# A change to a kernel

A Trainium2 kernel in raw Bass. Each change is traced through the code before it is run; then its result is given, and at the end why.

## The inputs

From the reference program:

~~~python
D_MODEL = 1024
BATCH = 1
SEQ = 512
DEPTH = 2
D_CONV = D_MODEL
CONV_WIDTH = 3
RET_HEADS = 4
RET_QK_DIM = 128
RET_V_DIM = 256
RET_QK = RET_HEADS * RET_QK_DIM
RET_V = RET_HEADS * RET_V_DIM
CHUNK = 128
ROPE_BASE = 10000.0
D_FF = 4 * D_MODEL
EPS = 1e-6
MAX_START = 1024
IN_SIZES = (D_CONV, D_CONV, D_CONV, RET_QK, RET_QK, RET_V, RET_V, D_MODEL, D_MODEL)
D_IN = 3 * D_CONV + 2 * RET_QK + 2 * RET_V + 2 * D_MODEL
DEPTH_2 = 1
GRID_W = 64
CTX_LEN = 256
N_MIXERS = 2
N_MOD = 6
NORM_EPS = 1e-6
NA_HEADS = 16
NA_HEAD_DIM = D_MODEL // NA_HEADS
NA_WIN_H = 8
NA_WIN_W = 16
HY_FILTER_WIDTH = 64
HY_EMB_DIM = 33
HY_BANDS = (HY_EMB_DIM - 1) // 2
HY_SHORT_WIDTH = 3
HY_DECAY_TARGET = 1e-2
HY_SHORT_DECAY_PCT = 0.3
HY_LONG_DECAY_PCT = 1.5
D_FF_2 = 2816
FFN_CONV_WIDTH = 3
_drawn_inputs = setup_inputs
def setup_inputs(seed=0):
    out = dict(first_inputs(seed))
    for name, value in second_inputs(seed + 1).items():
        if name != "x":
            out[name + "_2"] = value
    return out
def setup_inputs(seed=0):
    import zlib
    import numpy as np
    out = dict(_drawn_inputs(seed))
    spreads = {}
    factors = {'ret_norm': 6.576,
     'norm_final': 2.727,
     'l0_norm1_2': 7.842,
     'l0_na_q_gain_2': 8.0,
     'l0_na_k_gain_2': 8.0,
     'l0_na_rpb_2': 8.0,
     'l0_ffn_conv_b_2': 31.567,
     'l0_norm2_2': 8.0}
    for name, (base, spread) in spreads.items():
        noise = np.random.default_rng([zlib.crc32(name.encode()), seed]).standard_normal(out[name].shape)
        drawn = base * np.exp(spread * noise) if base else spread * noise
        out[name] = __import__('jax').numpy.asarray(drawn.astype(out[name].dtype))
    for name, factor in factors.items():
        out[name] = (out[name] * factor).astype(out[name].dtype)
    return out
~~~

## The kernel

This version passes the check below. Parts that the changes do not touch are left out, as marked.

~~~python
from contextlib import ExitStack
import numpy as np
import concourse.bass as bass
from concourse import mybir
F32 = mybir.dt.float32
F32R = mybir.dt.float32r
I32 = mybir.dt.int32
ACT = mybir.ActivationFunctionType
ALU = mybir.AluOpType
AX_X = mybir.AxisListType.X
P = 128
D = 1024
DT = D // P
S = 512
DEPTH = 2
# ... lines 16 to 18 left out
LOW_COLS = 2 * P
# ... lines 20 to 22 left out
FF = 4 * D
FF_GROUPS = FF // D
V_WIDE = 512
# ... lines 26 to 40 left out
JOB_FF = JOB_O + O_JOBS
FF_GROUP_JOBS = 2 * DT
LAYER_JOBS = JOB_FF + FF_GROUPS * FF_GROUP_JOBS
# ... lines 44 to 50 left out
TILE_FF = TILE_H2 + DT
LAYER_TILES = TILE_FF + FF_GROUPS * DT
# ... lines 53 to 58 left out
MOD_GROUP = MOD_LAYER // FF_GROUPS
MOD_CTX = 2 * DT // FF_GROUPS
MOD_REST = MOD_GROUP - MOD_CTX
MOD_ORDER = [t for g in range(FF_GROUPS) for t in
             [g * MOD_CTX + s for s in range(MOD_CTX)] + [2 * DT + g * MOD_REST + s for s in range(MOD_REST)]]
MOD_ORDER += range(2 * DT + FF_GROUPS * MOD_REST, MOD_TILES)
CTX = 256
GRID_W, GRID_H = 64, S // 64
NH, HD = 16, 64
WIN = 16
# ... lines 69 to 79 left out
HEAD_KEYS = S + CTX
# ... lines 81 to 90 left out
FAST = ((0, 1), (0, 2), (0, 3), (1, 1), (1, 2))
FAST_JOBS = {L * LAYER_JOBS + JOB_FF + g * FF_GROUP_JOBS + 2 * j: (L, g, j)
             for L, g in FAST for j in range(DT // 2)}
PAIR_OF = {n: i for i, n in enumerate(sorted(FAST_JOBS))}
HALF_T = S // 2
HALF_K = DT // 2
T1, T2, T3, T4 = range(4)
PIECES = ("A11", "S3", "S2", "S4", "A12", "S1", "A22")
PLACE = {"A11": 0, "S3": 1, "S2": 2, "S4": 3, "A12": 4, "S1": 6, "A22": 7}
# ... lines 100 to 139 left out
def build(nc, x, ctx_in, weights, mod_weights, params, positions, decay, key_mask, rpb, block_ones, ident, out):
# ... lines 141 to 144 left out
    with ctx:
        sem = lambda name: ctx.enter_context(nc.semaphore(name))
        KB = 1024
        base = -(-nc.sbuf_base // 64) * 64
        def at(name, offset, shape, dt=F32):
# ... lines 150 to 155 left out
        A_hi, A_lo, Af, Alf = pair("A", 48 * KB)
# ... lines 157 to 174 left out
        root_of = lambda h: Alf[:, RH + h, :]
# ... lines 176 to 179 left out
        set_hi = at("set_hi", 160 * KB, [2 * RING, V_WIDE], F32R)
        set_lo = at("set_lo", 176 * KB, [2 * RING, V_WIDE], F32R)
        set_lo_f = at("set_lo_f", 176 * KB, [2 * RING, V_WIDE])
# ... lines 183 to 236 left out
        stat = at("stat", 204 * KB + 4 * PARAMS + 512 + 8 * MOD_TILES + 256, [12])
        MIN, SUM, INV, IDLE = 0, 2, 4, 6
        CTX_BANK, SUM_BANK, SCORE_BANKS, TURN_BANK, OUT_BANK = 2, 3, (4, 5), 6, 7
        ps = ctx.enter_context(nc.psum_tensor("ps", [P, 8, 512], F32))
        NORM_BANK, MOD_BANK, TOKEN_BANK = 4, 5, 6
        mod_turns = ps[:, MOD_BANK:MOD_BANK + 3, :].rearrange("p b (s n) -> p (b s) n", n=P)
        RET_BANKS, VAR_BANK = (4, 5, 1), 0
        O_BANKS = (2, 6)
# ... lines 245 to 250 stand in the diff
        w_lo_ready = sem("w_lo_ready")
        jobs_done = sem("jobs_done")
        bank_free = sem("bank_free")
        tiles_ready = sem("tiles_ready")
        ev_ready = sem("ev_ready")
        ss_ready = sem("ss_ready")
        ms_ready = sem("ms_ready")
        rt_ready = sem("rt_ready")
# ... lines 259 to 306 left out
        mod_reduced = sem("mod_reduced")
# ... lines 308 to 336 left out
        piece_summed = {piece: sem(f"{piece}_summed") for piece in ("S1", "S2", "S3", "S4")}
        piece_high = {piece: sem(f"{piece}_high") for piece in PIECES if piece != "A22"}
        piece_low = {piece: sem(f"{piece}_low") for piece in PIECES if piece != "A22"}
        piece_used = {piece: sem(f"{piece}_used") for piece in PIECES if piece != "S4"}
        first_copied = sem("first_copied")
        second_kept = sem("second_kept")
        third_kept = sem("third_kept")
        c22_added = sem("c22_added")
        c21_added = sem("c21_added")
        diff_ready = sem("diff_ready")
        diff_scaled = sem("diff_scaled")
        t_whole = sem("t_whole")
# ... lines 349 to 354 stand in the diff
        def vector(which, m=0, who=0):
            if who:
                return mod_ctx[:, (which * DT + m) * 2:(which * DT + m) * 2 + 1]
            at_tile = MOD_ORDER.index(which * DT + m)
            return mod[:, at_tile * 2:at_tile * 2 + 1]
        def all_of(which, who=0):
            if who:
                return mod_ctx[:, 2 * which * DT:2 * (which + 1) * DT].rearrange(
# ... lines 363 to 366 left out
            first = MOD_ORDER.index(which * DT)
            return mod[:, 2 * first:2 * (first + DT)].rearrange("p (g s w) -> p g s w", s=MOD_CTX, w=2)[:, :, :, 0]
        def by_tile(ap, first, count, offset=0):
            return ap[:, offset + 2 * first:offset + 2 * (first + count)].rearrange("p (s w) -> p s w", w=2)[:, :, 0]
# ... lines 371 to 382 left out
        def job_of(T, kind):
            return ATT_JOB + 3 * T + ("k", "q", "v").index(kind)
        def ctx_values(T):
            return ps[:, CTX_BANK, CTX:2 * CTX] if T else ps[:, OUT_BANK, 0:CTX]
        def ctx_sums(T):
            return ps[:, CTX_BANK, CTX:2 * CTX] if T else ps[:, SUM_BANK, 0:CTX]
        def place(piece, pair):
            return PLACE[piece] + (2 * (pair % 2) if piece == "S4" else 0)
# ... lines 391 to 396 stand in the diff
            j, i = FAST_JOBS[n][2], PAIR_OF[n]
            if j == 0:
                engine.wait_ge(jobs_done, n + place(piece, i) // 2 + 1)
            elif piece == "S4":
                engine.wait_ge(jobs_done, n + 2)
            else:
                engine.wait_ge(piece_used[piece], i)
        def head_bias(head, kind):
# ... lines 405 to 410 left out
        def _(sp):
# ... lines 412 to 421 left out
            def load_rounds(first, last):
                with sp.Fori(first, last) as i:
# ... lines 424 to 426 left out
            def load(n):
                before = n - RING
                if before - before % 2 in PAIR_OF:
                    if before % 2 == 0:
                        sp.wait_ge(w_lo_ready, before + 2)
                        sp.wait_ge(piece_summed["S1"], PAIR_OF[before] + 1)
# ... lines 433 to 437 left out
            for L, g in FAST:
# ... lines 439 to 471 left out
        def _(pool):
            def low(n, q, hi=None, lo=None, first=False):
                if hi is None:
                    hi, lo = w_hi[:, q, :], w_lo[:, q, :]
                pool.wait_ge(w_hi_ready, n + 1)
                for c in range(V_WIDE if first else 0, BLK, LOW_COLS):
                    last = nc.gpsimd.tensor_tensor(lo[:, c:c + LOW_COLS], w_raw[:, q, c:c + LOW_COLS],
                                                   hi[:, c:c + LOW_COLS].bitcast(F32), ALU.subtract)
                last.then_inc(w_lo_ready, 1)
            def low_rounds(first, last):
                with pool.Fori(first, last) as i:
                    for q in range(RING):
                        low(i * RING + q, q)
            def piece_lows(piece, n):
                i = PAIR_OF[n]
                s = place(piece, i)
                whole = raw_of(piece, n) if piece[0] == "A" else set_lo_f[:, s, :]
                if piece == "S2":
                    pool.wait_ge(piece_summed["S4"], i + 1)
                if piece == "A22":
                    pool.wait_ge(w_hi_ready, n + 2)
                else:
                    pool.wait_ge(piece_high[piece], i + 1)
                for c in range(0, V_WIDE, LOW_COLS):
                    last = nc.gpsimd.tensor_tensor(set_lo[:, s, c:c + LOW_COLS], whole[:, c:c + LOW_COLS],
                                                   set_hi[:, s, c:c + LOW_COLS].bitcast(F32), ALU.subtract)
                if piece == "A22":
# ... lines 499 to 504 stand in the diff
                core = L * LAYER_JOBS + JOB_G + EARLY_G + RING - 1
                low_rounds(L * LAYER_JOBS // RING + (L == 0), core // RING)
                for n in range(core // RING * RING, core):
                    low(n, n % RING)
                for h in range(RH):
                    pool.wait_ge(o_copied, L * RH + (h + 1))
                    nc.gpsimd.tensor_tensor(Alf[:, h, :], Alf[:, h, :], Alf[:, RH + h, :],
                                            ALU.add).then_inc(squares_added, 1)
# ... lines 513 to 515 left out
                for g in range(FF_GROUPS):
                    n = L * LAYER_JOBS + JOB_FF + g * FF_GROUP_JOBS
                    if (L, g) not in FAST:
                        continue
                    low_rounds(done, n // RING)
                    for piece in ("A11", "S2", "A12", "S4", "A22"):
                        piece_lows(piece, n)
                    for j in range(DT // 2):
                        m = n + 2 * j
                        if j + 1 < DT // 2:
# ... lines 526 to 534 stand in the diff
                if head < 2:
                    pool.wait_ge(bias_cleared, 1)
                pool.wait_ge(toep_loaded[head % 2], (head // 2 + 1) * 16)
                if head >= BIAS_SLOTS:
                    T, a = divmod(head - BIAS_SLOTS, 2)
                    pool.wait_ge(min_ready, 2 * STEPS * T + 2 * (STEPS - 1) + a + 1)
                for kind in range(3):
                    n = REAL_KEYS[kind]
                    o = (head % BIAS_SLOTS) * BIAS_LEN + kind * KEYS + REAL[kind].start
                    t = TOEPLITZ_OFF[kind]
                    last = nc.gpsimd.tensor_tensor(
                        bias[:, o:o + n], mask_sb[:, MASK_OFF[kind]:MASK_OFF[kind] + n],
                        toeplitz[:, head % 2, t:t + n], ALU.subtract)
# ... lines 548 to 565 left out
        def _(pe):
# ... lines 567 to 571 left out
            def job(n, q, hi, lo, tiles, kt=DT, bank=None):
                pe.wait_ge(w_lo_ready, n + 1)
                pe.wait_ge(bank_free, n + 1)
                for k in range(kt):
                    if tiles is not None:
                        pe.wait_ge(tiles_ready, tiles + (k + 1))
                    mm = product(ps[:, q if bank is None else bank, :], (w_hi[:, q, k * P:(k + 1) * P], w_lo[:, q, k * P:(k + 1) * P]),
                                 (hi[:, k, :], lo[:, k, :]), k == 0, k == kt - 1)
                mm.then_inc(jobs_done, 1)
            def jobs(n0, count, hi, lo, tiles, kt=DT):
                with pe.Fori(0, count // RING) as i:
                    for q in range(RING):
                        job(n0 + i * RING + q, q, hi, lo, tiles, kt)
            def quarter(piece, n, dst, B, start=False):
                i = PAIR_OF[n]
                s = place(piece, i)
# ... lines 588 to 591 left out
                for k in range(HALF_K):
                    cols = slice(k * P, (k + 1) * P)
                    mm = product(dst, (set_hi[:, s, cols], set_lo[:, s, cols]), B(k), start and k == 0, k == HALF_K - 1, True)
                if piece == "S4":
# ... lines 596 to 598 left out
            def fast_pair(n, part):
                i, q = PAIR_OF[n], n % RING
# ... lines 601 to 609 left out
                elif part == 7:
                    quarter("S3", n, c21, T(T3), start=True)
                elif part == 6:
                    pe.wait_ge(first_copied, i + 1)
                    quarter("S2", n, c12, T(T2))
                elif part == 2:
                    pe.wait_ge(first_copied, i + 1)
                    quarter("A12", n, c11, B21)
                elif part == 5:
                    pe.wait_ge(second_kept, i + 1)
                    quarter("S1", n, c12, T(T1))
                elif part == 4:
                    pe.wait_ge(third_kept, i + 1)
                    quarter("A22", n, c21, T(T4))
                else:
                    pe.wait_ge(c22_added, i + 1)
                    quarter("S4", n, c12, B22)
            def norm_sum(v, by_token=False):
                pe.wait_ge(ss_ready, v + 1)
                if by_token:
                    if v:
                        pe.wait_ge(mod_reduced, v // 2 * FF_GROUPS)
# ... lines 632 to 640 left out
            def first_products():
                pe.wait_ge(h_high, 1)
                pe.wait_ge(first_split, 1)
                for t in range(TOK):
                    nc.tensor.matmul(ps[:, t, :], H_hi[:, 0, t * P:(t + 1) * P], w_hi[:, 0, 0:V_WIDE],
                                     start=True, stop=False)
                pe.wait_ge(tiles_ready, 1)
                for t in range(TOK):
                    nc.tensor.matmul(ps[:, t, :], H_lo[:, 0, t * P:(t + 1) * P], w_hi[:, 0, 0:V_WIDE],
                                     start=False, stop=False)
                pe.wait_ge(first_low, 1)
# ... lines 652 to 665 stand in the diff
                    mm.then_inc(jobs_done, 1)
            def value_jobs(L, n0, tiles):
                pe.wait_ge(bank_free, n0 + RING)
                for i in range(V_JOBS // RING):
                    if i == 1:
                        pe.wait_ge(rt_ready, 2 * L + 1)
                        if L:
                            pe.wait_ge(mod_read, L)
                    for q in range(RING):
# ... lines 675 to 679 left out
                        elif halves:
# ... lines 681 to 683 left out
                        for kk in range(1 if halves and q == 0 else 0, V_TILES):
# ... lines 685 to 687 left out
                            pe.wait_ge(tiles_ready, tiles + (k + 1))
# ... lines 689 to 694 left out
            def attention(L, n):
# ... lines 696 to 698 left out
                def scores(u):
                    h, j = divmod(u, TOK)
                    if j == 0:
                        pe.wait_ge(tiles_ready, L * LAYER_TILES + TILE_QK + 2 * (h + 1))
# ... lines 703 to 705 left out
                    product(ps[:, RET_BANKS[u % 3], 0:S - j * P], (A_hi[:, RH + h, k_tile], A_lo[:, RH + h, k_tile]),
                            (A_hi[:, h, j * P:S], A_lo[:, h, j * P:S]), True, True).then_inc(sc_ready, 1)
# ... lines 708 to 720 left out
                def variance(h):
# ... lines 722 to 724 left out
                    nc.tensor.matmul(ps[:, VAR_BANK, :], ones[:, :], Alf[:, h, :], start=True,
# ... lines 726 to 748 left out
            for L in range(DEPTH):
# ... lines 750 to 764 left out
                            job(n + JOB_MIX + i * RING + q, q, H_hi, H_lo, tiles + TILE_H)
                        else:
                            job(n + JOB_MIX + i * RING + q, q, B_hi, B_lo, tiles + TILE_BZ)
                jobs(n + JOB_O, O_JOBS, A_hi, A_lo, tiles + TILE_MIX)
                for g in range(FF_GROUPS):
                    hi, lo = (C_hi, C_lo) if (L, g) == (DEPTH - 1, FF_GROUPS - 1) else (A_hi, A_lo)
                    ng = n + JOB_FF + g * FF_GROUP_JOBS
                    ready = tiles + TILE_FF + g * DT
# ... lines 773 to 782 stand in the diff
                            fast_pair(m, 6)
                            if j:
                                fast_pair(m - 2, 3)
                            fast_pair(m, 5 if j == DT // 2 - 1 else 2)
# ... lines 787 to 796 stand in the diff
                            job(ng + DT + m, m % RING, hi, lo, None)
                    elif g == 0:
                        job(ng, 0, H_hi, H_lo, tiles + TILE_H2)
                        norm_sum(2 * L + 1)
                        for m in range(1, DT):
                            job(ng + m, m % RING, H_hi, H_lo, tiles + TILE_H2)
                    elif L == DEPTH - 1 and g == FF_GROUPS - 1:
                        for m in range(DT):
                            job(ng + m, m % RING, H_hi, H_lo, tiles + TILE_H2)
# ... lines 806 to 809 left out
                    else:
                        jobs(ng, DT, H_hi, H_lo, tiles + TILE_H2)
                    if (L, g) not in FAST:
                        jobs(ng + DT, DT, hi, lo, ready)
                    pe.wait_ge(mod_summed, L * FF_GROUPS + g + 1)
                    if L == 0 and g == 0:
                        pe.wait_ge(ident_loaded, 16)
                    pe.wait_ge(mod_reduced, L * FF_GROUPS + g)
# ... lines 818 to 827 left out
            def dense(T, kind, first, last):
                n = job_of(T, kind)
                if first == 0:
# ... lines 831 to 837 left out
                for k in range(first, last):
                    if T == 0 and kind == "k":
                        pe.wait_ge(tiles_ready, ATT_TILE + (k + 1))
# ... lines 841 to 844 left out
            def dense_ctx(T, kind):
# ... lines 846 to 853 left out
                elif T:
# ... lines 855 to 861 left out
            def head_sums(T, kind):
# ... lines 863 to 866 left out
                elif kind == "k":
# ... lines 868 to 888 left out
            def scores(g):
# ... lines 890 to 896 left out
                first = (T % 2) * HEAD_KEYS + KEY0[i]
                for a, (l, r) in enumerate(((0, 0), (0, 1), (1, 0))):
                    for head in range(2):
                        rows = slice(HD * head, HD * head + HD)
                        mm = nc.tensor.matmul(
                            ps[:, SCORE_BANKS[head], :], (q_hi, q_lo)[l][rows, T % 2, i * P:(i + 1) * P],
                            (k_hi, k_lo)[r][rows, first:first + 2 * step].rearrange("p (a n) -> p a n", n=step)[:, :, 0:KEYS],
# ... lines 904 to 932 left out
            def output(m, first, last):
                if first == 0:
# ... lines 935 to 941 left out
                for k in range(first, last):
                    pe.wait_ge(o_split, k + 1)
                    mm = product(ps[:, m, :], weight_tiles(WO_JOB + m, k), (B_hi[:, k, :], A_lo[:, k, :]),
# ... lines 945 to 947 left out
            def output_ahead(first, last):
                if first == 0:
                    pe.wait_ge(w_lo_ready, WO_JOB + WO_AHEAD + 1)
                    pe.wait_ge(min_ready, 2 * STEPS * TILES)
                for k in range(first, last):
                    pe.wait_ge(o_split, k + 1)
                    mm = product(ps[:, WO_BANK, :], (wo_hi[:, k * P:(k + 1) * P], wo_lo[:, k * P:(k + 1) * P]),
                                 (B_hi[:, k, :], A_lo[:, k, :]), k == 0, k == DT - 1)
# ... lines 956 to 964 left out
            def pair_job(n, q0, ready, counted, hi, lo):
                pe.wait_ge(w_lo_ready, n + q0 + 2)
                pe.wait_ge(bank_free, n + q0 + 2)
                for k in range(DT):
                    pe.wait_ge(ready, counted + k + 1)
                    for q in range(q0, q0 + 2):
                        mm = product(ps[:, q, :], weight_tiles(n + q, k), (hi[:, k, :], lo[:, k, :]),
# ... lines 972 to 990 left out
            pe.wait_ge(mod_reduced, DEPTH * FF_GROUPS)
# ... lines 992 to 1090 left out
            for k in range(DT):
                mm = product(ps[:, 1, :], (w5_hi[:, k * P:(k + 1) * P], w5_lo[:, k * P:(k + 1) * P]),
                             (B_hi[:, k, :], A_lo[:, k, :]), k == 0, k == DT - 1)
            mm.then_inc(jobs_done, 1)
            for m in range(WO_AHEAD + 2, DT):
                job(WO_JOB + m, m % RING, B_hi, A_lo, None)
            n, tile = FF2_ROUND * RING, ATT_TILE + 2 * DT
            for g, kt in enumerate(FF2_GROUPS):
                hi, lo = ((A_hi, A_lo), (B_hi, B_lo))[g % 2]
                if g == 0:
# ... lines 1101 to 1103 left out
                    pair_job(n, 2, tiles_ready, ATT_TILE + DT, H_hi, H_lo)
# ... lines 1105 to 1107 left out
                jobs(n + 2 * kt, DT, hi, lo, tile, kt)
# ... lines 1109 to 1111 left out
        def _(act):
# ... lines 1113 to 1168 left out
                    ahead(r, q)
            def piece_highs(piece, n):
                i = PAIR_OF[n]
                s = place(piece, i)
                if piece[0] == "A":
                    block = n + (piece[1] == "2")
                    act.wait_ge(w_loaded[block % RING], (block // RING + 1) * 16)
                    free_of(act, piece, n)
# ... lines 1177 to 1183 stand in the diff
                else:
                    high.then_inc(piece_high[piece], 1)
            def copy_first(n):
                q = n % RING
                act.wait_ge(piece_used["A11"], PAIR_OF[n] + 1)
                nc.scalar.activation(ps[:, q + 1, 0:HALF_T], ps[:, q, 0:HALF_T], ACT.Copy).then_inc(first_copied, 1)
            def keep_second(n):
                i = PAIR_OF[n]
                act.wait_ge(piece_used["S2"], i + 1)
# ... lines 1193 to 1195 left out
            def keep_third(n):
                i = PAIR_OF[n]
                act.wait_ge(piece_used["S3"], i + 1)
# ... lines 1199 to 1201 left out
            def squares_of(n, t):
                i, m = PAIR_OF[n], 2 * FAST_JOBS[n][2] + t
                act.wait_ge(bank_free, n + RING + 2 - t)
                nc.scalar.activation(Alf[:, m, :], E[:, t, :], ACT.Square)
                nc.scalar.activation(A_hi[:, m, :], E[:, t, :], ACT.Square).then_inc(e_squared, 1)
            def block_high(n, last_pair=None):
# ... lines 1208 to 1211 left out
                else:
                    act.wait_ge(piece_used["S3"], PAIR_OF[last_pair] + 1)
                nc.scalar.activation(w_hi[:, s, :], w_raw[:, s, :], ACT.Copy).then_inc(w_hi_ready, 1)
            def fast_up(n0):
                for j in range(DT // 2):
                    n = n0 + 2 * j
                    more = j + 1 < DT // 2
                    copy_first(n)
                    if j:
                        piece_highs("S1", n)
                    if more:
                        piece_highs("A11", n + 2)
                    keep_third(n)
                    if more:
                        piece_highs("S3", n + 2)
                    if j:
                        piece_highs("A22", n)
                    if not more:
# ... lines 1230 to 1233 left out
                    if more:
                        piece_highs("S2", n + 2)
                        piece_highs("S4", n + 2)
                    if j:
                        squares_of(n - 2, 0)
                    if more:
                        piece_highs("A12", n + 2)
# ... lines 1241 to 1245 left out
            def down_high(n0, m, L, g):
                if m + 3 < DT:
                    block_high(n0 + m + 3)
                elif (L, g + 1) in FAST:
                    first = n0 + DT
                    for piece in (("A11", "S3"), ("S2", "S4"), ("A12",))[m - 5]:
                        piece_highs(piece, first)
                    if m == DT - 1:
                        piece_highs("S1", first)
                        piece_highs("A22", first)
                else:
                    block_high(n0 + m + 3)
            def scaled_halves(L):
                gain = lambda k: par[:, PAR_NORM2 + L * PAR_LAYER + k:PAR_NORM2 + L * PAR_LAYER + k + 1]
                for k in range(HALF_K):
                    last = nc.scalar.activation(T_lo_f[:, T3, k, :], X[:, k, HALF_T:S], ACT.Copy, scale=gain(k))
                last.then_inc(diff_scaled, 1)
                act.wait_ge(diff_ready, L + 1)
                for k in range(HALF_K):
                    last = nc.scalar.activation(T_lo_f[:, T1, k, :], T_lo_f[:, T1, k, :], ACT.Copy, scale=gain(k))
# ... lines 1266 to 1283 left out
            def first_half(q, half):
                if q == 0 and half == 0:
                    act.wait_ge(first_weights_loaded, 16)
                elif q == 0 or half == 0:
# ... lines 1288 to 1292 left out
            for j in range(X_PARTS):
                part = slice(j * X_PART, (j + 1) * X_PART)
                for m in range(j * X_PART, (j + 1) * X_PART):
                    if m == 0:
                        act.wait_ge(first_tile_loaded, 16)
                    elif m == 1 or m % X_PART == 0:
# ... lines 1299 to 1312 left out
            for L in range(DEPTH):
# ... lines 1314 to 1326 left out
                def turned_high(job):
                    act.wait_ge(qk_turned, L * QK_JOBS + job + 1)
                    nc.scalar.activation(A_hi[:, qk_place(job), :], Alf[:, qk_place(job), :],
# ... lines 1330 to 1349 left out
                for h in range(RH):
                    act.wait_ge(pv_done, L * (RH * TOK) + TOK * (h + 1))
                    for t in range(2):
                        nc.scalar.activation(Clf[:, 2 * h + t, :], ps[:, O_BANKS[h % 2] + t, :], ACT.Copy)
                        sq = nc.scalar.activation(Alf[:, h + RH * t, :], ps[:, O_BANKS[h % 2] + t, :], ACT.Square)
# ... lines 1355 to 1367 left out
                for g in range(FF_GROUPS):
                    rg = r + (JOB_FF + g * FF_GROUP_JOBS) // RING
                    act.wait_ge(mod_used, L * FF_GROUPS + g + 1)
                    act.dma_start(mod_w[:, :, :], mod_weights[L * FF_GROUPS + g]).then_inc(mod_loaded, 16)
                    if (L, g) in FAST:
                        fast_up(rg * RING)
                    elif g == 0:
                        norm_round(rg, 2 * L + 1)
                        scaled_halves(L)
                        for q in range(RING):
                            ahead(rg + 1, q)
                            t_highs(L, (T3, T1, T2, T4)[q])
                    elif L == DEPTH - 1 and g == FF_GROUPS - 1:
# ... lines 1381 to 1397 left out
                    if g < FF_GROUPS - 1:
# ... lines 1399 to 1410 left out
            act.wait_ge(mod_used, DEPTH * FF_GROUPS + 1)
# ... lines 1412 to 1562 left out
        def _(dve):
            fence = dve.drain
            V = nc.vector
            def split(whole, hi, lo, ready=tiles_ready):
                fence()
                V.tensor_copy(hi, whole)
                fence()
                V.tensor_tensor(lo, whole, hi.bitcast(F32), ALU.subtract).then_inc(ready, 1)
# ... lines 1571 to 1581 left out
            def stream_low(v, m, gain):
                dve.wait_ge(h_high, v * DT + (m + 1))
                V.scalar_tensor_tensor(out=H_lo[:, m, :], in0=X[:, m, :], scalar=gain(m), in1=H_hi[:, m, :].bitcast(F32),
                                       op0=ALU.mult, op1=ALU.subtract).then_inc(tiles_ready, 1)
# ... lines 1586 to 1656 left out
            def first_low_half(q):
                dve.wait_ge(first_split, q + 1)
                V.tensor_tensor(w_lo[:, q, 0:V_WIDE], w_raw[:, q, 0:V_WIDE], w_hi[:, q, 0:V_WIDE].bitcast(F32),
                                ALU.subtract).then_inc(first_low, 1)
# ... lines 1661 to 1690 left out
            for L in range(DEPTH):
# ... lines 1692 to 1698 left out
                def value_low(tile):
                    dve.wait_ge(v_high, L * V_JOBS + tile + 1)
                    V.tensor_tensor(V_lo[:, tile % TOK, v_columns(tile)], centered(tile),
                                    V_hi[:, tile % TOK, v_columns(tile)].bitcast(F32),
                                    ALU.subtract).then_inc(tiles_ready, 1)
# ... lines 1704 to 1731 left out
                def turned_low(job):
                    m = qk_place(job)
                    dve.wait_ge(qk_high, L * QK_JOBS + job + 1)
                    V.tensor_tensor(A_lo[:, m, :], Alf[:, m, :], A_hi[:, m, :].bitcast(F32),
                                    ALU.subtract).then_inc(tiles_ready, 1)
                for job in range(QK_JOBS):
# ... lines 1738 to 1746 left out
                    V.tensor_tensor(Alf[:, qk_place(job), :], Cf[:, 0, :], Cf[:, 1, :], ALU.add).then_inc(qk_turned, 1)
# ... lines 1748 to 1816 left out
                with dve.Fori(0, PAIR_JOBS // RING) as i:
                    for q in range(0, RING, 2):
# ... lines 1819 to 1821 left out
                        V.tensor_tensor(Alf[:, i * 2 + q // 2, :], Af[:, q, :], ps[:, q + 1, :],
                                        ALU.mult).then_inc(bank_free, 1)
                with dve.Fori(0, PAIR_JOBS // RING) as i:
                    for q in range(0, RING, 2):
# ... lines 1826 to 1831 left out
                        V.tensor_tensor(Alf[:, m, :], Cf[:, 4, :], Alf[:, m, :], ALU.add)
                        split(Alf[:, m, :], A_hi[:, m, :], A_lo[:, m, :])
# ... lines 1834 to 1845 left out
                def ctx_low(m):
                    dve.wait_ge(hc_high, m + 1)
                    V.scalar_tensor_tensor(out=HC_lo[:, m, :], in0=HC_lo_f[:, m, :], scalar=vector(SH1, m, 1),
                                           in1=HC_hi[:, m, :].bitcast(F32), op0=ALU.add,
                                           op1=ALU.subtract).then_inc(hc_ready, 1)
                def t_diffs():
                    V.tensor_tensor(T_lo_f[:, T1, :, :], X[:, 0:HALF_K, HALF_T:S], X[:, 0:HALF_K, 0:HALF_T],
                                    ALU.subtract).then_inc(diff_ready, 1)
                def t_sums(t):
                    dve.wait_ge(diff_scaled, 2 * L + (1 if t == T3 else 2))
                    fence()
                    half = slice(0, HALF_T) if t == T4 else slice(HALF_T, S)
                    for k in range(HALF_K):
                        last = V.scalar_tensor_tensor(out=T_lo_f[:, t, k, :], in0=X[:, HALF_K + k, half],
                                                      scalar=column(PAR_NORM2 + HALF_K + k, L),
                                                      in1=T_lo_f[:, {T3: T3, T2: T1, T4: T2}[t], k, :],
                                                      op0=ALU.mult, op1=ALU.subtract)
                    last.then_inc(t_whole, 1)
                def t_lows(t):
                    dve.wait_ge(t_high, 4 * L + (2, 3, 1, 4)[t])
                    V.tensor_tensor(T_lo[:, t, :, :], T_lo_f[:, t, :, :], T_hi[:, t, :, :].bitcast(F32),
                                    ALU.subtract).then_inc(t_ready, 1)
# ... lines 1868 to 1885 stand in the diff
                            if opening:
                                t_step(s)
                            q, m = s % RING, i * RING + s
                            if context and s == 2:
                                dve.wait_ge(ctx_squared, 1)
                                V.tensor_reduce(ctx_sum[:, :], ctx_sq[:, :, :].rearrange("p k t -> p t k"), AX_X,
                                                ALU.add).then_inc(ctx_ss_ready, 1)
                            if context and s == 5:
# ... lines 1894 to 1901 left out
                            V.scalar_tensor_tensor(out=lo_f[:, m, :], in0=E[:, q % 2, :], scalar=0.0, in1=E[:, q % 2, :],
                                                   op0=ALU.max, op1=ALU.mult)
                            split(lo_f[:, m, :], hi[:, m, :], lo[:, m, :])
                def sum_of(piece, n):
                    i = PAIR_OF[n]
                    s = place(piece, i)
                    a11, a12 = (w_raw[:, n % RING, h * V_WIDE:(h + 1) * V_WIDE] for h in range(2))
                    a21, a22 = (w_raw[:, (n + 1) % RING, h * V_WIDE:(h + 1) * V_WIDE] for h in range(2))
# ... lines 1910 to 1927 stand in the diff
                    dve.wait_ge(third_kept, i + 1)
                    dve.wait_ge(piece_used["S1"], i + 1)
                    V.tensor_tensor(second_out[:, HALF_T:S], ps[:, n % RING + 1, 0:HALF_T], kept[:, 1, :],
                                    ALU.add).then_inc(c22_added, 1)
                def second_of(n):
                    i = PAIR_OF[n]
                    dve.wait_ge(piece_used["A22"], i + 1)
                    V.tensor_tensor(second_out[:, 0:HALF_T], ps[:, THIRD_BANK[i % 2], 0:HALF_T], kept[:, 0, :],
                                    ALU.add).then_inc(c21_added, 1)
                    fence()
                    V.scalar_tensor_tensor(out=E[:, 1, :], in0=second_out[:, :], scalar=0.0, in1=rstd[:, :],
                                           op0=ALU.max, op1=ALU.mult).then_inc(bank_free, 1)
                def first_of(n):
                    q = n % RING
                    dve.wait_ge(jobs_done, n + 2 + RING)
                    V.scalar_tensor_tensor(out=halves(E[:, 0, :]), in0=ps[:, q:q + 2, 0:HALF_T],
                                           scalar=0.0, in1=halves(rstd[:, :]), op0=ALU.max,
                                           op1=ALU.mult).then_inc(bank_free, 1)
                def fast_low(n, t):
# ... lines 1947 to 1953 stand in the diff
                        more = j + 1 < DT // 2
                        if j:
                            add_c22(n - 2)
                            sum_of("S1", n)
                        if more:
                            sum_of("S3", n + 2)
                        if j:
                            sum_low("S1", n)
# ... lines 1962 to 1973 stand in the diff
                    first_of(last)
                    fast_low(last, 1)
                    fast_low(last, 0)
                def first_pair(n, m):
                    if m == 4:
                        sum_of("S3", n)
                    elif m == 5:
                        sum_of("S2", n)
                        sum_of("S4", n)
                        sum_low("S3", n)
                    elif m == 7:
                        sum_of("S1", n)
                        sum_low("S1", n)
                def mod_step(g, k):
                    if k == 0:
                        dve.wait_ge(mod_loaded, (L * FF_GROUPS + g + 1) * 16)
# ... lines 1990 to 1998 left out
                                                          scalar=cond[:, k, who:who + 1], in1=acc,
                                                          op0=ALU.mult, op1=ALU.add)
                    return step
                def ff_down(rg, g):
                    last_group = g == FF_GROUPS - 1
                    gain = lambda m: column(PAR_NORM1 + m, L + 1)
                    for m in range(DT):
                        step = mod_step(g, m)
# ... lines 2007 to 2012 stand in the diff
                            fence()
                        elif L == DEPTH - 1:
                            if m < 6:
                                ctx_block(2 + m)
                            if m == 6:
                                ctx_low(DT - 1)
                            if m:
                                finish_last(m - 1)
                        elif m:
# ... lines 2022 to 2024 left out
                    elif last_group:
                        finish_stream(2 * L + 2, DT - 1, gain).then_inc(ss_ready, 1)
                for g in range(FF_GROUPS):
                    rg = r + (JOB_FF + g * FF_GROUP_JOBS) // RING
                    very_last = (L, g) == (DEPTH - 1, FF_GROUPS - 1)
                    if (L, g) in FAST:
                        fast_up(rg * RING)
                    else:
                        ff_up(rg, *((C_hi, C_lo, Clf) if very_last else (A_hi, A_lo, Alf)),
                              context=very_last, opening=g == 0)
                    ff_down(rg + DT // RING, g)
                    dve.wait_ge(mod_used, L * FF_GROUPS + g + 2)
                    first = (L * FF_GROUPS + g) * MOD_GROUP
                    reduced = V.tensor_reduce(by_tile(mod, first, MOD_GROUP), mod_turns[:, 0:MOD_GROUP, :], AX_X, ALU.add)
# ... lines 2039 to 2041 left out
                    reduced.then_inc(mod_reduced, 1)
# ... lines 2043 to 2056 left out
                else:
# ... lines 2058 to 2061 left out
                    V.tensor_tensor(by_step[:, :, :, 1], all_of(SH2), by_step[:, :, :, 0].bitcast(F32),
                                    ALU.subtract).then_inc(shift_split, 1)
# ... lines 2064 to 2076 left out
            def shifted_low(m, count, shift):
                dve.wait_ge(h_high, (DEPTH * 2 + (shift == SH2)) * DT + count + 1)
                V.scalar_tensor_tensor(out=H_lo[:, m, :], in0=Hlf[:, m, :], scalar=vector(shift, m),
                                       in1=H_hi[:, m, :].bitcast(F32), op0=ALU.add,
                                       op1=ALU.subtract).then_inc(tiles_ready, 1)
# ... lines 2082 to 2107 left out
            def item_parts(T, kind):
                if kind == "q":
                    return [x[:, T % 2, :] for x in (q_lo_f, q_hi, q_lo)]
                first = (T % 2) * HEAD_KEYS + (S if kind == "kc" else 0)
                return [x[:, first:first + (CTX if kind == "kc" else S)] for x in (k_lo_f, k_hi, k_lo)]
            def item_scaled(T, kind):
                root, gain = {"kc": (sq_kc, par[:, PAR_KG:PAR_KG + 1]), "k": (sq_k, par[:, PAR_KG:PAR_KG + 1]),
                              "q": (sq_q, gains[:, 3 * DT:3 * DT + 1])}[kind]
                whole = item_parts(T, kind)[0]
# ... lines 2117 to 2120 left out
                V.scalar_tensor_tensor(out=whole, in0=whole, scalar=gain, in1=root[:, :], op0=ALU.mult, op1=ALU.mult)
            def item_split(T, kind):
                whole, hi, lo = item_parts(T, kind)
                split(whole, hi, lo, item_ready[kind])
# ... lines 2125 to 2145 left out
            def values_turned(T, part):
                first, count = 4 * part, 4 - part
                dve.wait_ge(v_mm, 2 * T + part + 1)
                V.tensor_copy(v_sb[:, T % 2, first:first + count, :].rearrange("p a v -> p (a v)"),
                              ps[:, SUM_BANK, 0:count * P]).then_inc(v_ready, 1)
            def output(T):
# ... lines 2152 to 2154 left out
                V.tensor_tensor(A_lo[:, T, :], ps[:, OUT_BANK, :], B_hi[:, T, :].bitcast(F32),
                                ALU.subtract).then_inc(o_split, 1)
# ... lines 2157 to 2195 left out
            def wo_part(m):
                fence()
                dve.wait_ge(wo_high, m + 1)
                V.scalar_tensor_tensor(out=C_lo[:, m, :], in0=X[:, m, :], scalar=gains[:, 2 * DT + m:2 * DT + m + 1],
                                       in1=C_hi[:, m, :].bitcast(F32), op0=ALU.mult,
                                       op1=ALU.subtract).then_inc(wo_parts, 1)
# ... lines 2202 to 2228 left out
            for g, kt in enumerate(FF2_GROUPS):
                hi, lo, lo_f = ((A_hi, A_lo, Alf), (B_hi, B_lo, Blf))[g % 2]
                def pair(i, t):
# ... lines 2232 to 2250 left out
                    split(lo_f[:, k, :], hi[:, k, :], lo[:, k, :])
# ... lines 2252 to 2277 left out
def hybrid_stream(w_in, w_conv_out, w_ret_out, w_o, w_up, w_down):
    t = tiles_of(w_in)
    conv_b, conv_c, conv_u = t[0:DT], t[DT:2 * DT], t[2 * DT:3 * DT]
    at = 3 * DT
# ... lines 2282 to 2286 left out
    both = lambda *parts: np.stack(parts, 1).reshape(-1, P, D)
    blocks = [v, qk, g, both(conv_c, conv_u, conv_b), both(gate_b, tiles_of(w_ret_out)),
              both(gate_a, tiles_of(w_conv_out)), tiles_of(w_o)]
    for i in range(FF_GROUPS):
# ... lines 2291 to 2313 left out
def key_masks():
    masks = []
    for tile, kind in ((0, 0), (1, 1), (3, 2)):
        qc = tile * (P // GRID_H) + np.arange(P) // GRID_H
        kc = (KEY0[tile] + np.arange(KEYS)) // GRID_H
        first = np.clip(qc - WIN // 2, 0, GRID_W - WIN)[:, None]
        masks.append(np.where((kc >= first) & (kc < first + WIN), 0.0, MASKED)[:, REAL[kind]])
# ... lines 2321 to 2372 left out
~~~

## The check

Each version is built for the chip and then run in the instruction-level simulator with its race detector on. The run must end, and the outputs must be finite and agree with the reference within bounds. A version can fail by a data race, a semaphore race, a deadlock, NaN or inf, wrong values, a read of memory that it has not written, or a refusal by the build. The simulator fills memory that was never written with NaN and refuses most reads of bytes that still belong to an earlier tile. The race detector takes semaphore waits and drains, with what follows from them, as order. Queue order serves between TensorE's matmuls and transposes, except in the row-tile case below; on another engine it does not order a compute instruction's write after an earlier compute instruction's read, whatever the distance. It also counts as data races, when nothing orders them, two engines on one PSUM bank and 32-partition quadrant, reads included; two matmuls from different row tiles of one tiling mode into one bank and quadrant; and two Pool instructions in which different Q7 cores both read or both write the same 16 partitions, the cores being counted from each operand's start partition. A wait on an engine's compute instruction covers its earlier compute instructions. Most reads of SBUF or PSUM bytes last written under another tensor's name are refused, padding included.

## Change 1, to the kernel above

~~~diff
--- before.py
+++ after.py
@@ -245,6 +245,7 @@
         WO_BANK, SHIFT_BANK = 5, 6
         EARLY_BANKS = (0, 6)
         THIRD_BANK = (4, 7)
+        SUM_OF_BANK = {"S3": 5, "S4": 5, "S2": 6, "S1": 6}
         WARM_UP = 14
         w_loaded = [sem(f"w_loaded{q}") for q in range(RING)]
         w_hi_ready = sem("w_hi_ready")
@@ -349,6 +350,7 @@
         t_high = sem("t_high")
         t_ready = sem("t_ready")
         e_squared = sem("e_squared")
+        early_lows = sem("early_lows")
         conv_ready = sem("conv_ready")
         out_stored = sem("out_stored")
         by_group = mod[:, :].rearrange("p (g s w) -> p g s w", s=MOD_GROUP, w=2)
@@ -391,6 +393,10 @@
         def raw_of(piece, n):
             block, half = {"A11": (0, 0), "A12": (0, 1), "A22": (1, 1)}[piece]
             return w_raw[:, (n + block) % RING, half * V_WIDE:(half + 1) * V_WIDE]
+        def sum_place(piece, n):
+            if FAST_JOBS[n][2] == 0:
+                return set_lo_f[:, place(piece, PAIR_OF[n]), :]
+            return ps[:, SUM_OF_BANK[piece], :]
         def halves(ap):
             return ap.rearrange("p (a n) -> p a n", n=HALF_T)
         def free_of(engine, piece, n):
@@ -499,6 +505,13 @@
                     last.then_inc(w_lo_ready, 2)
                 else:
                     last.then_inc(piece_low[piece], 1)
+            def tile_lows(n, t):
+                m = 2 * FAST_JOBS[n][2] + t
+                pool.wait_ge(e_squared, 2 * PAIR_OF[n] + 2 - t)
+                for c in range(0, S, LOW_COLS):
+                    last = nc.gpsimd.tensor_tensor(A_lo[:, m, c:c + LOW_COLS], Alf[:, m, c:c + LOW_COLS],
+                                                   A_hi[:, m, c:c + LOW_COLS].bitcast(F32), ALU.subtract)
+                last.then_inc(early_lows, 1)
             for n in range(RING):
                 low(n, n, first=n < 2)
             for L in range(DEPTH):
@@ -526,9 +539,10 @@
                             piece_lows("A11", m + 2)
                         if j:
                             piece_lows("A22", m)
+                            tile_lows(m - 2, 1)
+                            tile_lows(m - 2, 0)
                         if j + 1 < DT // 2:
-                            for piece in ("S2", "S4", "A12"):
-                                piece_lows(piece, m + 2)
+                            piece_lows("A12", m + 2)
                     done = (n + DT) // RING
                 low_rounds(done, (L + 1) * LAYER_JOBS // RING)
             def head_biases(head):
@@ -652,14 +666,17 @@
                 for t in range(TOK):
                     nc.tensor.matmul(ps[:, t, :], H_hi[:, 0, t * P:(t + 1) * P], w_lo[:, 0, 0:V_WIDE],
                                      start=False, stop=False)
-            def down_part(n, first, last, hi, lo, ready):
+            def down_part(L, g, n, first, last, hi, lo, ready):
                 q = n % RING
                 if first == 0:
                     pe.wait_ge(w_lo_ready, n + 1)
                     pe.wait_ge(bank_free, n + 2 - n % 2)
                 for at in range(first, last):
                     k = READY_ORDER[at]
-                    pe.wait_ge(tiles_ready, ready + at + 1)
+                    if at < 6:
+                        pe.wait_ge(early_lows, 6 * FAST.index((L, g)) + at + 1)
+                    else:
+                        pe.wait_ge(tiles_ready, ready + at + 1)
                     mm = product(ps[:, q, :], (w_hi[:, q, k * P:(k + 1) * P], w_lo[:, q, k * P:(k + 1) * P]),
                                  (hi[:, k, :], lo[:, k, :]), at == 0, at == DT - 1)
                 if last == DT:
@@ -773,10 +790,11 @@
                     if (L, g) in FAST:
                         if g == 1:
                             pe.wait_ge(t_ready, 4 * (L + 1))
-                        pe.wait_ge(mod_reduced, L * FF_GROUPS + g)
                         pairs = [ng + 2 * j for j in range(DT // 2)]
                         for j, m in enumerate(pairs):
                             fast_pair(m, 1)
+                            if j == 1:
+                                pe.wait_ge(mod_reduced, L * FF_GROUPS + g)
                             fast_pair(m, 7)
                             if j:
                                 fast_pair(m - 2, 4)
@@ -787,10 +805,10 @@
                             fast_pair(m, 2 if j == DT // 2 - 1 else 5)
                         fast_pair(pairs[-1], 4)
                         fast_pair(pairs[-1], 3)
-                        down_part(ng + DT, 0, 6, hi, lo, ready)
-                        down_part(ng + DT + 1, 0, 6, hi, lo, ready)
-                        down_part(ng + DT, 6, DT, hi, lo, ready)
-                        down_part(ng + DT + 1, 6, DT, hi, lo, ready)
+                        down_part(L, g, ng + DT, 0, 6, hi, lo, ready)
+                        down_part(L, g, ng + DT + 1, 0, 6, hi, lo, ready)
+                        down_part(L, g, ng + DT, 6, DT, hi, lo, ready)
+                        down_part(L, g, ng + DT + 1, 6, DT, hi, lo, ready)
                         for m in range(2, DT):
                             if m == 2:
                                 pe.wait_ge(bank_free, ng + DT + m + 2)
@@ -1177,7 +1195,9 @@
                     whole = raw_of(piece, n)
                 else:
                     act.wait_ge(piece_summed[piece], i + 1)
-                    whole = set_lo_f[:, s, :]
+                    if FAST_JOBS[n][2]:
+                        free_of(act, piece, n)
+                    whole = sum_place(piece, n)
                 high = nc.scalar.activation(set_hi[:, s, :], whole, ACT.Copy)
                 if piece == "A22":
                     high.then_inc(w_hi_ready, 2)
@@ -1868,18 +1888,12 @@
                 def t_step(s):
                     if s == 0:
                         t_diffs()
-                    elif s == 1:
+                    elif s == 2:
                         t_sums(T3)
-                    elif s == 2:
+                    elif s == 4:
                         t_sums(T2)
-                        t_lows(T3)
-                    elif s == 3:
+                    elif s == 6:
                         t_sums(T4)
-                        t_lows(T1)
-                    elif s == 5:
-                        t_lows(T2)
-                    elif s == 6:
-                        t_lows(T4)
                 def ff_up(rg, hi, lo, lo_f, context=False, opening=False):
                     with dve.Fori(0, 1 if context or opening else DT // RING) as i:
                         for s in range(DT if context or opening else RING):
@@ -1910,18 +1924,18 @@
                     if piece == "S3":
                         for b in range(n, n + 2):
                             dve.wait_ge(w_loaded[b % RING], (b // RING + 1) * 16)
-                    else:
-                        fence()
-                    free_of(dve, piece, n)
-                    a, b, op = {"S3": (a11, a21, ALU.subtract), "S2": (a22, set_lo_f[:, place("S3", i), :], ALU.subtract),
-                                "S4": (a12, set_lo_f[:, place("S2", i), :], ALU.subtract),
+                    fence()
+                    if FAST_JOBS[n][2] == 0:
+                        free_of(dve, piece, n)
+                    a, b, op = {"S3": (a11, a21, ALU.subtract), "S2": (a22, sum_place("S3", n), ALU.subtract),
+                                "S4": (a12, sum_place("S2", n), ALU.subtract),
                                 "S1": (a21, a22, ALU.add)}[piece]
-                    V.tensor_tensor(set_lo_f[:, s, :], a, b, op).then_inc(piece_summed[piece], 1)
+                    V.tensor_tensor(sum_place(piece, n), a, b, op).then_inc(piece_summed[piece], 1)
                 def sum_low(piece, n):
                     i = PAIR_OF[n]
                     s = place(piece, i)
                     dve.wait_ge(piece_high[piece], i + 1)
-                    V.tensor_tensor(set_lo[:, s, :], set_lo_f[:, s, :], set_hi[:, s, :].bitcast(F32),
+                    V.tensor_tensor(set_lo[:, s, :], sum_place(piece, n), set_hi[:, s, :].bitcast(F32),
                                     ALU.subtract).then_inc(piece_low[piece], 1)
                 def add_c22(n):
                     i = PAIR_OF[n]
@@ -1947,7 +1961,7 @@
                     m = 2 * FAST_JOBS[n][2] + t
                     dve.wait_ge(e_squared, 2 * PAIR_OF[n] + 2 - t)
                     V.tensor_tensor(A_lo[:, m, :], Alf[:, m, :], A_hi[:, m, :].bitcast(F32),
-                                    ALU.subtract).then_inc(tiles_ready, 1)
+                                    ALU.subtract).then_inc(tiles_ready, DT - 1 if t else 1)
                 def fast_up(n0):
                     for j in range(DT // 2):
                         n = n0 + 2 * j
@@ -1962,12 +1976,13 @@
                             second_of(n - 2)
                         if more:
                             sum_of("S2", n + 2)
+                            sum_low("S3", n + 2)
+                            sum_low("S2", n + 2)
                             sum_of("S4", n + 2)
-                            sum_low("S3", n + 2)
                         if j:
                             first_of(n - 2)
-                            fast_low(n - 2, 1)
-                            fast_low(n - 2, 0)
+                        if more:
+                            sum_low("S4", n + 2)
                     last = n0 + DT - 2
                     add_c22(last)
                     second_of(last)
@@ -2007,6 +2022,8 @@
                         if m == DT - 1:
                             step.then_inc(mod_summed, 1)
                         add_to_stream(rg + m // RING, m // RING, m % RING)
+                        if g == 0 and 0 < m < 5:
+                            t_lows((T3, T1, T2, T4)[m - 1])
                         if (L, g + 1) in FAST:
                             first_pair((rg + DT // RING) * RING, m)
                         if not last_group:
~~~

### Trace

**Step 1. The hunks, in order.**
- New `SUM_OF_BANK`: S3 and S4 go to PSUM bank 5, S2 and S1 to bank 6.
- New semaphore `early_lows`.
- `sum_place`: the first pair of a group (j = 0) keeps `set_lo_f`. Other pairs use `ps[:, bank, :]`.
- Pool `tile_lows`: A_lo from Alf and A_hi, in `early_lows`.
- Pool loop: drops the S2 and S4 lows of `m + 2` and adds two `tile_lows` of `m - 2`.
- PE `down_part`: the first six k tiles wait on `early_lows`.
- PE: the `mod_reduced` wait moves from the group start to j == 1, before part 7. The `down_part` calls pass L and g.
- ACT `piece_highs`: for j > 0 it calls `free_of` itself and reads `sum_place`.
- DVE `t_step`: the lows leave, and the sums sit at s = 2, 4, 6.
- DVE `sum_of` and `sum_low`: the operands become `sum_place`. `free_of` runs only for j = 0, and the fence is now unconditional.
- `fast_low` increments `tiles_ready` by 7 and then 1. The order in `fast_up` changes.
- `ff_down` gains `t_lows` at m = 1..4 when g == 0.

**Step 2. Operand legality.** S2 for j > 0 is a22 (SBUF) minus bank 5, written to bank 6. S4 is a12 minus bank 6, written to bank 5. S3 and S1 have two SBUF inputs. Each instruction has at most one PSUM tensor input, the writes are F32, and a 512-wide F32 result is exactly one bank. Pool keeps only pieces of kind A for j > 0, and its S2 and S4 calls are for the first pair, which lies in SBUF. Nothing is illegal here.

**Step 3. Mod banks against banks 5 and 6.** `mod_turns` covers banks 5 to 7. DVE reduces it before the next group's `fast_up`, and every `sum_of` starts with `fence()`, so the first write of bank 5 follows that read. In the other direction, PE waits on `mod_summed`, which DVE increments after all its sums of the group. Each `sum_low` has also waited for ACT's `piece_high`, so ACT's reads are covered too.

**Step 4. Is the moved `mod_reduced` wait late?** `THIRD_BANK = (4, 7)` is indexed by i % 2. With four pairs per group, j = 0 uses bank 4 and j = 1 uses bank 7. Bank 4 is outside `mod_turns`, and the wait stands before `fast_pair(m, 7)` of j = 1. The definitions of c11 and c12 are left out. `copy_first` and `first_of` place the pair's own outputs in banks q and q + 1. The printed lines show no hazard.

**Step 5. Counts.** `tile_lows` runs for j = 1, 2, 3 on pairs 0, 1, 2, twice each, which gives 6 increments per group. `6 * FAST.index((L, g)) + at + 1` with at = 0..5 ends at exactly 6. The last pair then gives `tiles_ready` +7 and +1, so the waits `ready + 7` and `ready + 8` are met one by one, and the total of 8 tiles is preserved. A `tile_lows` wait of 2i + 1 for t = 1 and 2i + 2 for t = 0 matches the `e_squared` order of the old `fast_low`.

**Step 6. `t_lows`.** T2's sum reads the T1 whole and T4's reads the T2 whole. All sums now finish in `ff_up`, before any low overwrites them. The lows follow ACT's order T3, T1, T2, T4 with `t_high` values 1, 2, 3, 4. They reach 4(L + 1) on `t_ready` before g = 1.

**Step 7. Writes over bank 6.** Trip j of `fast_up`: `sum_of("S1", n)` writes bank 6 after `sum_low("S2", n)` of trip j - 1, which waited for `piece_high["S2"]`. `sum_of("S2", n + 2)` follows `sum_low("S1", n)`. `sum_of("S4")` reads bank 6 after `sum_low("S2")` has waited for ACT's S2 read. Bank 6 is kept to one engine at a time.

**Step 8. Bank 5, by hand, trip j = 0.** n is pair 0 and n + 2 is pair 1, so `FAST_JOBS[n + 2][2]` is 1 and S3 lies in bank 5. With `if j` false, DVE issues:
1. `sum_of("S3", n + 2)`: writes bank 5 and increments `piece_summed["S3"]`.
2. `sum_of("S2", n + 2)`: `fence()`, then reads `sum_place("S3", n)`, which is bank 5.
3. `sum_low("S3", n + 2)`: `dve.wait_ge(piece_high["S3"], i + 1)`, the first wait for ACT.

ACT, in the same trip, runs `keep_third(n)` and then `piece_highs("S3", n + 2)`. It waits for `piece_summed["S3"]` at i + 1 and for `piece_used["S3"]` at i through `free_of`, then runs `nc.scalar.activation(set_hi[:, s, :], whole, ACT.Copy)` with `whole` being bank 5.

**Step 9. Does anything order ACT's read against DVE's S2 read?** DVE before ACT would need ACT to wait on something after `sum_of("S2")`. The ACT waits are `piece_summed["S3"]`, raised by the earlier instruction, and `piece_used["S3"]` for pair n, a PE event fed by earlier pieces. ACT before DVE would need a DVE wait on `piece_high["S3"]`, or on something after it, ahead of S2. `sum_of` has only `fence()`, a drain of DVE itself, and `free_of` is now skipped for j > 0. Neither direction is ordered.

**Step 10. Middle trip, j = 1.** Between S3 and S2, DVE waits for `piece_high["S1"]` of n and `piece_used["A22"]` of n - 2. ACT issues the S1 high before the S3 high, and PE's A22 use of n - 2 waits for nothing that follows the S3 high of n + 2. ACT's read of bank 5 stays unordered against DVE's. j = 3 has no `more`, so it is absent there.

**Step 11. Do two reads count?** The Trainium skill's PSUM page says that ScalarE and VectorE on one bank and quadrant at once raise a collision, reads against reads included, with wrong data for the readers. The check counts the same. Both accesses span 128 partitions of bank 5. In the old code S3 was in SBUF, where two reads were harmless.

**Step 12. Hang check.** DVE's new waits for the S2 and S4 highs of n + 2 need ACT, which needs `piece_used` and `jobs_done` of older pairs. Those need `add_c22(n - 2)` and `second_of(n - 2)`, which DVE issues earlier. Pool's `tile_lows` waits for ACT's squares, and the printed DVE waits in the trip do not depend on it. No cycle appears in the printed lines.

**Step 13. Weighing.** Counts, operands and mod banks hold. The one fault is bank 5, read by ACT for the S3 high and by DVE for S2 without order. It is first met in group (0, 1) at j = 0, in every schedule as far as ordering goes. The forecast is a data race reported on PSUM bank 5.

Verdict before the run: it fails with a data race (chance of passing: 7 in 100).

### Result

The version failed with a data race.

~~~text
PsumBankConflict: PSUM bank conflict (core 0): Activation READ(ps) and the earlier DVE READ(ps) both use PSUM bank 5, partitions 0-31, and nothing orders them: the earlier instruction is DVE instruction #446 and engine Activation is only synchronized with DVE instructions through #445.
Prior Instruction I-16093 : DVE TensorTensor out=[dt.float32@ps_set+3072:[[4096, 128], [1, 512]]] in=[dt.float32@w_raw_66_set+3584:[[4096, 128], [1, 512]], dt.float32@ps_set+2560:[[4096, 128], [1, 512]]] op=AluOpType.subtract  update:S[S2_summed]++1
Current Instruction I-12721 : ACT Activation wait:S[S3_used]>=1 out=[dt.float32r@set_hi_86_set+512:[[4096, 128], [1, 512]]] in=[dt.float32@ps_set+2560:[[4096, 128], [1, 512]], 0, 1, 0] func=ActivationFunctionType.Copy  update:S[S3_high]++1
~~~

## Trying a fix

Steps 8 and 9 found this: DVE #446 is the S2 subtraction of pair 1, reading `ps_set+2560` (bank 5) and writing bank 6 at +3072. Activation's S3 copy, past `S3_used>=1`, reads bank 5 synchronized only through #445. DVE must wait for `piece_high["S3"]` before S2.

~~~diff
--- before.py
+++ after.py
@@ -1976,6 +1976,6 @@
                             second_of(n - 2)
                         if more:
+                            sum_low("S3", n + 2)
                             sum_of("S2", n + 2)
-                            sum_low("S3", n + 2)
                             sum_low("S2", n + 2)
                             sum_of("S4", n + 2)
~~~

`sum_low("S3", n + 2)` already waits for ACT's S3 copy; placed first, its wait also covers the S2 read. It writes `set_lo`, so bank 5 keeps the whole sum that S2 needs. ACT reaches its S3 copy without S2 of the same pair, so no cycle is added. S4's fence still precedes its write of bank 5. The risk left is a second fault in the left-out lines that the first one hid. Chance of passing: 82 in 100.

The patched version failed with a data race.

~~~text
RaceCondition: Single-core race (core 0)
WRITE(E_97) without proper synchronization with prior op READ(E_97) which is Activation instruction #273, but this WRITE is only synchronized with Activation instructions through #271.
Prior Instruction I-12825 : ACT Activation out=[dt.float32r@A_hi_54_set+2048:[[4096, 128], [1, 512]]] in=[dt.float32@E_97_set:[[2048, 128], [1, 512]], 0, 1, 0] func=ActivationFunctionType.Square  update:S[e_squared]++1
[cut]
~~~

### A second try, on top of the first

The first race is gone; another that it hid shows. ACT's prior square reads `E[:, 0, :]` into `A_hi` at 2048 = 4 * 512, so m = 4: pair 2, t = 0. The message is cut before it describes the writer. The next printed write of that half is likely `first_of(last)`. Before the change, DVE's `fast_low(n - 2, 0)` waited for these squares; the change moved that work to Pool and took DVE's wait away. In earlier trips `sum_low("S1", n)` still covers the older squares; after the last trip no later S1 does. The sync through #271 likely comes from `second_kept` through PE. A repair needs `e_squared` at 2 * (i - 1) + 2 = 2i before pair i overwrites either half. `second_of` writes E[:, 1, :] and always precedes `first_of`, so one wait there serves both.

~~~diff
--- before.py
+++ after.py
@@ -1946,4 +1946,5 @@
                 def second_of(n):
                     i = PAIR_OF[n]
+                    dve.wait_ge(e_squared, 2 * i)
                     dve.wait_ge(piece_used["A22"], i + 1)
                     V.tensor_tensor(second_out[:, 0:HALF_T], ps[:, THIRD_BANK[i % 2], 0:HALF_T], kept[:, 0, :],
~~~

The wait counts both squares of every earlier pair, so each half of E is read before DVE overwrites it. Squares of pair i need `bank_free` from `second_of` or `first_of` of pair i, so uncounted increments follow the wait. A cycle is unlikely: the old `fast_low` waited for the same counts earlier in DVE's order. What remains is a further race, in left-out lines, that leaned on the removed DVE waits. Chance of passing: 82 in 100.

The patched version passed the check.

The runs confirm the swap for bank 5 and, with the added wait, a clean check; the patched version was not run on a chip. Both cure their faults, but no run tested the wait alone. The second try's 2i "before pair i overwrites either half" is one count too strict for `second_of`: 2i - 1 serves `E[:, 1, :]`, and only `first_of` needs 2i. The first try's "must" is also too strict: ACT's copy ordered behind DVE's S2 read would satisfy the same rule. The first forecast put a hidden fault "in the left-out lines"; the dropped waits, the t = 0 squares and the writes of `E` are printed, but the place of `keep_second` among the squares is not. The cut message does not show the writer, and the `second_kept` route was a guess.

## Why change 1 failed

The deciding rule, in both the check and the Trainium skill's PSUM page, is that two engines on one bank and quadrant must be ordered, reads included.

The second fault has another rule: a write of a buffer must be ordered after every earlier read of the same bytes on another engine, by waits or by what follows from them. The `e_squared` waits of `fast_low` in the loop had given `E` that order.

A chip would be harmed where the bank 5 reads overlap: the PSUM page measured read against read raising `PSUM_COLLISION`, with mostly wrong data for the readers.

The trace in hindsight. The forecast was right. Steps 8 and 9 decided it and hold.

Step 13 says "The one fault is bank 5", which overlooks a second one: the first try's run reported a race on `E`. The trace listed the new order in `fast_up`, and step 12 weighed the lows that moved to Pool for a hang, but nothing weighed the waits that left DVE with them.

That run showed `E[:, 0, :]`. Whether `E[:, 1, :]` was exposed too rests on ACT's order in left-out lines; the patched version's wait covers both.

Step 4 rested partly on left-out definitions of c11 and c12.

To carry over. When a temporary moves from SBUF to PSUM, check every pair of accesses by different engines to its bank and quadrant, reads against reads included, for an order given by a wait or by what follows from one. When a block leaves an engine's loop, list the waits that left with it and the buffers they protected.
